# A change to a kernel

A Trainium2 kernel in Tile for eight cores. Each change is traced through the code before it is run; then its result is given, and at the end why.

## The inputs

From the reference program:

~~~python
D_MODEL = 1024
BATCH = 1
SEQ = 256
DEPTH = 1
MLA_HEADS = 8
MLA_Q_LORA = 384
MLA_KV_LORA = 256
MLA_DN = 64
MLA_DR = 32
MLA_DV = 64
ROPE_THETA = 10000.0
Q_BLOCK = 128
SSM_HEADS = 16
SSM_HEAD_DIM = 64
SSM_D_INNER = SSM_HEADS * SSM_HEAD_DIM
SSM_GROUPS = 4
SSM_STATE = 64
SSM_CONV = 5
SSM_CHUNK = 128
SSM_CONV_DIM = SSM_D_INNER + 2 * SSM_GROUPS * SSM_STATE
CNV_CH = 512
CNV_WIDTH = 31
N_EXPERTS = 32
TOP_K = 4
D_FF = 1024
SWIGLU_LIMIT = 7.0
SWIGLU_ALPHA = 1.702
MOE_BLOCK = 128
DN_ALPHA = (2 * DEPTH) ** 0.25
DN_BETA = (8 * DEPTH) ** -0.25
IN_SIZES = (MLA_Q_LORA, MLA_KV_LORA, MLA_DR,
            SSM_D_INNER, SSM_CONV_DIM, 2 * SSM_HEADS,
            CNV_CH, CNV_CH,
            3 * D_MODEL)
N_IN = sum(IN_SIZES)
kernel_name = "hybrid_mla_ssd_conformer_moe_deepnorm"
~~~

The reference program's inputs, by name, type and shape, before any split over the cores:

~~~text
x: bfloat16 [1, 256, 1024]
w_in: bfloat16 [1, 1024, 7360]
b_in: bfloat16 [1, 7360]
mla_q_norm: bfloat16 [1, 384]
mla_kv_norm: bfloat16 [1, 256]
mla_w_uq: bfloat16 [1, 384, 768]
mla_w_ukv: bfloat16 [1, 256, 1024]
w_br_attn: bfloat16 [1, 512, 1024]
ssm_conv_w: bfloat16 [1, 5, 1536]
ssm_conv_b: bfloat16 [1, 1536]
ssm_dt_bias: bfloat16 [1, 2, 16]
ssm_a_log: bfloat16 [1, 2, 16]
ssm_d: bfloat16 [1, 16]
ssm_norm: bfloat16 [1, 1024]
w_br_ssm: bfloat16 [1, 1024, 1024]
cnv_dw_w: bfloat16 [1, 31, 512]
cnv_dw_b: bfloat16 [1, 512]
cnv_ln_g: bfloat16 [1, 512]
cnv_ln_b: bfloat16 [1, 512]
w_br_conv: bfloat16 [1, 512, 1024]
b_br_conv: bfloat16 [1, 1024]
w_out: bfloat16 [1, 1024, 1024]
ln1_g: bfloat16 [1, 1024]
ln1_b: bfloat16 [1, 1024]
router_w: bfloat16 [1, 1024, 32]
router_b: bfloat16 [1, 32]
moe_w_gate_up: bfloat16 [1, 32, 1024, 2048]
moe_b_gate_up: bfloat16 [1, 32, 2048]
moe_w_down: bfloat16 [1, 32, 1024, 1024]
moe_b_down: bfloat16 [1, 32, 1024]
ln2_g: bfloat16 [1, 1024]
ln2_b: bfloat16 [1, 1024]
~~~

## The kernel

This version passes the check below. Parts that the changes do not touch are left out, as marked.

~~~python
import ml_dtypes
import numpy as np
import concourse.bass as bass
from concourse import mybir
BF = mybir.dt.bfloat16
F32 = mybir.dt.float32
H = mybir.dt.float16
I32 = mybir.dt.int32
ALU = mybir.AluOpType
ACT = mybir.ActivationFunctionType
AX = mybir.AxisListType
EIGHT = ("core_a", "core_b", "hbm")
GROUPS = [list(range(8))]
ALPHA = 2.0 ** 0.25
C = 96
def input_shard_spec():
    s = EIGHT
    return {
        "mla_q_norm": (None, s), "mla_kv_norm": (None, s),
        "mla_w_uq": (None, None, s), "mla_w_ukv": (None, None, s),
        "w_br_attn": (None, None, s), "w_br_ssm": (None, None, s), "w_br_conv": (None, None, s),
        "ssm_dt_bias": (None, None, s), "ssm_a_log": (None, None, s), "ssm_d": (None, s), "ssm_norm": (None, s),
        "cnv_dw_w": (None, None, s), "cnv_dw_b": (None, s), "cnv_ln_g": (None, s), "cnv_ln_b": (None, s),
        "b_br_conv": (None, s), "w_out": (None, None, s),
        "moe_w_gate_up": (None, s, None, None), "moe_b_gate_up": (None, s, None),
        "moe_w_down": (None, s, None, None), "moe_b_down": (None, s, None), "ln2_g": (None, s), "ln2_b": (None, s),
    }
def _consts():
    i = np.arange(128)
    cb = np.zeros((128, 896), np.float32)
    cb[:, 0:128] = np.eye(128)
    cb[:, 128:256] = (i[:, None] <= i[None, :])
    cb[:, 256:384] = (i[:, None] >= i[None, :])
    cb[:, 384:512] = (i[:, None] < i[None, :])
    cb[:, 512:640] = i[None, :]
    cb[:, 640:768] = np.where(i[:, None] <= i[None, :], 0.0, -1e30)
    cb[:, 768:896] = np.where(i[:, None] >= i[None, :], 0.0, -1e30)
    cf = np.zeros((128, 128), np.float32)
    pos = (np.arange(256)[:, None] * 10000.0 ** (-np.arange(0, 32, 2) / 32.0)[None, :]).astype(np.float32)
    cos, sin = np.cos(pos), np.sin(pos)
    for t in range(2):
        c, s = cos[t * 128:(t + 1) * 128], sin[t * 128:(t + 1) * 128]
        cf[:, 32 * t:32 * t + 16] = c
        cf[:, 32 * t + 16:32 * t + 32] = c
        cf[:, 64 + 32 * t:64 + 32 * t + 16] = -s
        cf[:, 64 + 32 * t + 16:64 + 32 * t + 32] = s
    return cb.astype(ml_dtypes.bfloat16), cf
def kernel(tc, ins, outs):
    nc = tc.nc
    v, sc, gp, pe, sy = nc.vector, nc.scalar, nc.gpsimd, nc.tensor, nc.sync
    cb_np, cf_np = _consts()
    cb_d, cf_d = nc.inline_tensor(cb_np, name="kconsts_b"), nc.inline_tensor(cf_np, name="kconsts_f")
    pid = sy.partition_id()
# ... lines 54 to 56 left out
    b_in = ins["b_in"]
    def mm(out, l, r, first, last):
        return pe.matmul(out, lhsT=l, rhs=r, start=first, stop=last)
    def gather(out, src):
        with tc.collective(replica_groups=GROUPS, shared_outs=[out[:]], sems=1) as cc:
            (r,) = cc.sems
            inc = cc.remote_dma_broadcast_einops(out[:], src[:], remote_sem=r, repeat="R p f -> S p R f")
            cc.wait_inc(r, inc, acquire=[out[:]])
    def payload(pool, n, name, tag=""):
        snd = pool.tile([128, n], I32, name=name + "s")
        rcv = pool.tile([128, 8, n], I32, name=name + "r", tag=tag or name + "r")
        return snd, rcv
    wp = tc.alloc_tile_pool(name="wp", bufs=2)
    cp = tc.alloc_tile_pool(name="cp", bufs=1)
    pp = tc.alloc_tile_pool(name="pp", bufs=8, space=bass.MemoryType.PSUM)
    def ps(shape, dt=F32, name="ps"):
        return pp.tile(shape, dt, name=name, tag="ps")
    wgu, wdn = {}, {}
    def expert_tiles(e, pool):
        wgu[e] = pool.tile([128, 8, 2048], BF, name=f"wgu{e}", tag="wgu")
        wdn[e] = pool.tile([128, 8, 1024], BF, name=f"wdn{e}", tag="wdn")
    stream = []
    def paced(dst, src):
        d = sy.dma_start(out=dst, in_=src)
        shape = dst.shape
        size, run = 2, 2 * shape[-1]
        for n in shape:
            size *= n
        cost = size / (330e3 if run >= 512 else 180e3)
        k, tot = len(stream) - 1, 0.0
        while k >= 0 and tot < 2.4:
            tot += stream[k][1]
            k -= 1
        if k >= 0:
            tc.add_manual_dep(d.ins, stream[k][0].ins.name,
                              mybir.DependencyInfo(mybir.DependencyClass.Sync, mybir.DependencyReason.DATA),
                              reason="load stream depth")
        stream.append((d, cost))
    def load_gu(e):
        src = ins["moe_w_gate_up"][0, e].rearrange("(k p) n -> p k n", p=128)
        for k in range(8):
            for n in range(2):
                paced(wgu[e][:, k, n * 1024:n * 1024 + 1024], src[:, k, n * 1024:n * 1024 + 1024])
    def load_dn(e):
        src = ins["moe_w_down"][0, e].rearrange("(k p) n -> p k n", p=128)
        for k in range(8):
            paced(wdn[e][:, k, :], src[:, k, :])
    cb = cp.tile([128, 896], BF, name="cb")
    cf = cp.tile([128, 128], F32, name="cf")
    ident = cp.tile([128, 128], F32, name="ident")
    identb, triu, tril, triu_s = (cb[:, 128 * q:128 * q + 128] for q in range(4))
    iota = cb[:, 512:512 + C]
    negu, negl = cb[:, 640:768], cb[:, 768:896]
    onesb = cp.tile([128, 128], BF, name="onesb")
    half = cp.tile([128, 16], F32, name="half")
    lnb = cp.tile([128, 4, 128], F32, name="lnb")
    x1own = cp.tile([128, 2, 128], F32, name="x1own")
    g4w = cp.tile([128, 8, 204], I32, name="g4w")
    g4 = g4w[:].bitcast(BF)
    cst = cp.tile([128, 2, 32], F32, name="cst")
    gbc = cp.tile([128, 16], F32, name="gbc")
    bgu = cp.tile([128, 2048], BF, name="bgu")
    bdn = cp.tile([4, 1024], BF, name="bdn")
    identh = cp.tile([128, 128], H, name="identh")
    pb = tc.alloc_tile_pool(name="pb", bufs=1, side="right")
    p1 = tc.alloc_tile_pool(name="p1", bufs=1)
    def T(shape, dt, name, tag=""):
        return p1.tile(shape, dt, name=name, tag=tag or name)
    def B(shape, dt, name, tag=""):
        return pb.tile(shape, dt, name=name, tag=tag or name)
    sc.preload_act_table_set("natural_log_exp_and_others")
    xsb = T([128, 2, 1024], BF, "xsb", tag="tga")
    xv = ins["x"][0].rearrange("(t p) d -> p t d", p=128)
    sy.dma_start(out=xsb[:, 0, :], in_=xv[:, 0, :])
    sc.dma_start(out=cb[:, 0:128], in_=cb_d[:, 0:128])
    sc.dma_start(out=xsb[:, 1, :], in_=xv[:, 1, :])
    wc = T([128, 8, 96], BF, "wc")
    paced(wc[:, :, 0:48], win[:, :, bass.ds(pid * 48, 48)])
    paced(wc[:, :, 64:96], win[:, :, bass.ds(pid * 32 + 384, 32)])
    vra = T([128, 128], BF, "vra")
    vrb = T([128, 128], BF, "vrb")
    vrc = B([128, 128], BF, "vrc")
    vrd = B([16, 128], BF, "vrd")
    for q in (vra[:], vrb[:], vrc[:]):
        gp.memset(q, 0.0)
    grp_g = pid_g // 2
    grp = pid // 2
    def row(dst, src, eng=None):
        (eng or gp).dma_start(out=dst, in_=src)
    row(vra[0:1, 0:48], b_in[0:1, bass.ds(pid * 48, 48)], sy)
    row(vra[0:1, 64:96], b_in[0:1, bass.ds(pid * 32 + 384, 32)], sy)
    row(vra[1:2, 0:48], ins["mla_q_norm"][0:1, :])
    row(vra[1:2, 64:96], ins["mla_kv_norm"][0:1, :])
    row(vra[2:3, 0:64].rearrange("o (r c) -> o r c", c=32),
        b_in[0:1, 640:5824].rearrange("o (r c) -> o r c", c=2592)[:, :, 0:32])
    row(vra[3:4, 0:4], ins["ssm_dt_bias"][0].rearrange("d h -> (d h)")[None, :])
    row(vra[3:4, 4:8], ins["ssm_a_log"][0].rearrange("d h -> (d h)")[None, :])
    row(vra[3:4, 8:10], ins["ssm_d"][0:1, :])
    sc.dma_start(out=cb[:, 128:896], in_=cb_d[:, 128:896])
# ... lines 156 to 175 left out
    row(vrb[8:9, :].rearrange("o (r c) -> o r c", c=64),
        ins["ssm_conv_b"][0:1, 1024:1536].rearrange("o (r c) -> o r c", c=256)[:, :, bass.ds(grp_g * 64, 64)])
    row(vrb[7:8, :], ins["ssm_conv_b"][0:1, bass.ds(pid_g * 128, 128)])
    wbc = T([128, 8, 128], BF, "wbc", tag="d")
    paced(wbc[:, :, 0:64], win[:, :, bass.ds(grp * 64 + 2720, 64)])
    paced(wbc[:, :, 64:128], win[:, :, bass.ds(grp * 64 + 2976, 64)])
    row(vrb[9:10, :], ins["ssm_norm"][0:1, :], sy)
    row(vrb[10:11, 64:128], ins["cnv_ln_g"][0:1, :], sy)
    row(vrb[11:12, 64:128], ins["cnv_ln_b"][0:1, :], sy)
    row(cf[:], cf_d[:], sy)
    wqk = T([128, 8, 224], BF, "wqk")
    v.memset(wqk[:], 0.0)
    paced(wqk[0:48, :, 0:96], ins["mla_w_uq"][0].rearrange("(r p) f -> p r f", p=48))
    paced(wqk[64:96, :, 96:224], ins["mla_w_ukv"][0].rearrange("(r p) f -> p r f", p=32))
    wz = T([128, 8, 128], BF, "wz", tag="e")
    paced(wz[:], win[:, :, bass.ds(pid * 128 + 672, 128)])
    wg = B([128, 8, 3, 128], BF, "wg", tag="f")
    for j in range(3):
        paced(wg[:, :, j, :], win[:, :, bass.ds(pid * 128 + 4288 + 1024 * j, 128)])
    wb = B([128, 8, 128], BF, "wb")
    paced(wb[0:64], ins["w_br_attn"][0].rearrange("(r p) f -> p r f", p=64))
# ... lines 197 to 201 left out
    xown = B([128, 2, 128], BF, "xown")
    paced(xown[:], xv[:, :, bass.ds(pid * 128, 128)])
    rwv = ins["router_w"][0].rearrange("(r p) e -> p r e", p=128)
    rwb = B([128, 8, 32], BF, "rwb")
    paced(rwb[:], rwv)
    rwo = B([128, 32], BF, "rwo")
    paced(rwo[:], ins["router_w"][0][bass.ds(pid * 128, 128), :])
    row(vrc[3:4, :], ins["b_br_conv"][0:1, :], sy)
    row(vrc[0:3, :], b_in[0:1, 4288:7360].rearrange("o (r c) -> (o r) c", c=1024)[:, bass.ds(pid * 128, 128)], sy)
    row(vrc[4:5, :], ins["ln1_g"][0:1, bass.ds(pid * 128, 128)], sy)
    row(vrc[5:6, :], ins["ln1_b"][0:1, bass.ds(pid * 128, 128)], sy)
    row(vrc[6:7, :], ins["ln2_g"][0:1, :], sy)
    row(vrc[7:8, :], ins["ln2_b"][0:1, :], sy)
    row(vrc[8:9, 0:32], ins["router_b"][0:1, :], sy)
    row(vrd[0:8, :], ins["ln1_g"][0].rearrange("(r p) -> r p", p=128), sy)
    row(vrd[8:16, :], ins["ln1_b"][0].rearrange("(r p) -> r p", p=128), sy)
    v.memset(bgu[:], 0.0)
    for e in range(2):
        expert_tiles(e, wp)
        load_gu(e)
        load_dn(e)
    row(bgu[0:4, :], ins["moe_b_gate_up"][0], sy)
    row(bdn[:], ins["moe_b_down"][0], sy)
    def bcast(out, vr_, r, c0, n, first, last):
        return mm(out, identb[:, r:r + 1].to_broadcast([128, 128]), vr_[:, c0:c0 + n], first, last)
    def colbias(out, vr_, r, c0, m, n, first, last):
        return mm(out, vr_[:, c0:c0 + m], identb[:, r:r + 1].to_broadcast([128, n]), first, last)
    v.memset(onesb[:], 1.0)
    v.memset(half[:], -0.5)
    v.memset(wc[:, :, 48:64], 0.0)
    v.tensor_copy(out=identh[:], in_=identb)
    ii = T([128, 64], BF, "ii")
    v.tensor_copy(out=ii[0:64, :], in_=identb[0:64, 0:64])
    v.tensor_copy(out=ii[64:128, :], in_=identb[64:128, 64:128])
    order1 = tc.manual_schedule(engines={mybir.EngineType.PE})
    order1.__enter__()
    xT = T([128, 8, 256], BF, "xT")
    for h in range(2):
        px = ps([128, 4, 256], BF)
# ... lines 241 to 246 left out
        else:
            sc.copy(out=xT[:, 4:8, :], in_=px[:])
    def proj(w, m=128, last=True):
        o = ps([128, 256])
        for k in range(8):
            mm(o[0:m, :], w(k), xT[:, k, :], k == 0, last and k == 7)
        return o
# ... lines 254 to 262 left out
    sc.activation(out=csq[:], in_=pc[0:96, :], func=ACT.Square, bias=va[0:96, 0:1])
# ... lines 264 to 282 left out
    sc.activation(out=nA[:], in_=dtb[:, 4:8], func=ACT.Exp)
# ... lines 284 to 292 left out
    sc.activation(out=dneg[:], in_=dneg[:], func=ACT.Exp)
    sc.activation(out=dneg[:], in_=dneg[:], func=ACT.Ln, bias=1.0)
# ... lines 295 to 300 left out
    sc.activation(out=ldt[:], in_=dt[:], func=ACT.Ln)
    abc = T([128, 2, 4, 128], H, "abc")
    gp.tensor_copy(out=abc[:].rearrange("p a b c -> p (a b) c"),
                   in_=av[:].rearrange("p a b -> p (a b)").unsqueeze(2).to_broadcast([128, 8, 128]))
    def rstd(dst, src, mul, eps):
        n = dst.shape[1]
        v.tensor_scalar(out=dst, in0=src, scalar1=mul, scalar2=eps, op0=ALU.mult, op1=ALU.add)
        gp.tensor_tensor(out=dst, in0=dst, in1=half[:, 0:n], op=ALU.pow)
    pay1w, g1w = payload(pb, 130, "pay1")
# ... lines 310 to 326 left out
    gp.tensor_scalar(out=vrh[:], in0=vrb[:], scalar1=0.5, scalar2=None, op0=ALU.mult)
    def pre_conv(w, brow, name):
        o = proj(w)
        u = T([128, 260], H, name)
        gp.memset(u[:, 0:2], 0.0)
        gp.memset(u[:, 258:260], 0.0)
        sc.activation(out=u[:, 2:258], in_=o[:], func=ACT.Identity, bias=vc[:, brow:brow + 1])
        return u
    uxs = pre_conv(lambda k: wxs[:, k, :], 1, "uxs")
    ubc = pre_conv(lambda k: wbc[:, k, :], 2, "ubc")
    th = p1.tile([128, 256], F32, name="th", tag="slt", bufs=2)
    sc.activation(out=th[:], in_=pg[:], func=ACT.Tanh, bias=vh[:, 4:5], scale=0.5)
# ... lines 339 to 357 left out
    E = T([128, 2, 2, 384], F32, "E", tag="tga")
# ... lines 359 to 391 left out
    sinb = cf[:, 64:128].rearrange("p (t c) -> p t c", t=2)
    def rope(dst, src, name):
        ra = T([128, 2, 32], F32, "ra" + name)
        rb = T([128, 2, 32], F32, "rb" + name)
        v.tensor_tensor(out=ra[:], in0=src, in1=cosb, op=ALU.mult)
        v.tensor_tensor(out=rb[:, :, 0:16], in0=src[:, :, 16:32], in1=sinb[:, :, 0:16], op=ALU.mult)
        v.tensor_tensor(out=rb[:, :, 16:32], in0=src[:, :, 0:16], in1=sinb[:, :, 16:32], op=ALU.mult)
        v.tensor_tensor(out=dst, in0=ra[:], in1=rb[:], op=ALU.add)
# ... lines 400 to 414 left out
    sc.copy(out=qk[:, 0:2, 0:64], in_=pq[:, :, 0:64])
# ... lines 416 to 424 left out
    sc.activation(out=tbc[:], in_=pbc[:], func=ACT.Tanh)
# ... lines 426 to 431 left out
    txs = p1.tile([128, 256], F32, name="txs", tag="slt", bufs=2)
    sc.activation(out=txs[:], in_=pxs[:], func=ACT.Tanh)
# ... lines 434 to 448 left out
    for t in range(2):
        tt = slice(t, t + 1)
        v.tensor_reduce(out=nmx[:, tt], in_=psc[t][:], axis=AX.X, op=ALU.max, negate=True)
        v.tensor_tensor(out=nmx[:, tt], in0=nmx[:, tt], in1=rq[:, tt], op=ALU.mult)
        sc.activation(out=pr[:, t, :], in_=psc[t][:], func=ACT.Exp, bias=nmx[:, tt], scale=rq[:, tt], accum_out=sm[:, tt])
    pG = ps([128, 2, 256], name="pG")
    for t in range(2):
        mm(pG[:, t, :], bcT[:, 0, t * 128:(t + 1) * 128], bcT[:, 1, :], True, True)
    M = T([128, 2, 2, 256], BF, "M", tag="c")
# ... lines 458 to 460 left out
    for t in range(2):
        pe.transpose(out=pxt[:, t, :], in_=xs[:, t * 128:(t + 1) * 128], identity=identh[:])
    xst = T([128, 2, 128], H, "xst")
    sc.copy(out=xst[:], in_=pxt[:])
    for t in range(2):
        tt = slice(t, t + 1)
        v.reciprocal(out=sm[:, tt], in_=sm[:, tt])
        v.tensor_scalar(out=dgs[:, t, :], in0=identh[:], scalar1=sm[:, tt], scalar2=None, op0=ALU.mult)
        for kt in range(2):
            mm(ppt[:, kt, t * 128:(t + 1) * 128], pr[:, t, kt * 128:(kt + 1) * 128], dgs[:, t, :], True, True)
    pT = T([128, 2, 256], H, "pT")
    v.tensor_copy(out=pT[:, 0, :], in_=ppt[:, 0, :])
    sc.copy(out=pT[:, 1, :], in_=ppt[:, 1, :])
    pz = proj(lambda k: wz[:, k, :], last=False)
    colbias(pz[:], vrb, 0, 0, 128, 256, False, True)
    sz = T([128, 256], F32, "sz")
    tz = p1.tile([128, 256], F32, name="tz", tag="slt", bufs=2)
    sc.activation(out=tz[:], in_=pz[:], func=ACT.Tanh, scale=0.5)
    v.scalar_tensor_tensor(out=sz[:], in0=tz[:], scalar=1.0, in1=pz[:], op0=ALU.add, op1=ALU.mult)
    pY = ps([128, 256], name="pY")
# ... lines 481 to 489 left out
    sc.activation(out=ysq[:], in_=y1[:], func=ACT.Square)
# ... lines 491 to 498 left out
    sc.copy(out=pay1h[0:64, :], in_=pO[:])
# ... lines 500 to 502 left out
    rc = T([128, 2], F32, "rc")
    rstd(rc[:], mv[:, :, 1], 1.0, 1e-5)
    un = T([128, 2, 64], H, "un")
    for t in range(2):
        v.tensor_scalar(out=un[:, t, :], in0=u2[:, t, :], scalar1=mv[:, t, 0:1], scalar2=rc[:, t:t + 1], op0=ALU.subtract, op1=ALU.mult)
    put = ps([128, 2, 128], H)
    for t in range(2):
        pe.transpose(out=put[64:128, t, :], in_=un[:, t, :], identity=identh[:])
    hi = slice(64, 128)
    ct = p1.tile([128, 256], F32, name="ct", tag="slt", bufs=2)
    ch = T([128, 256], F32, "ch")
    putv = put[hi].rearrange("p a b -> p (a b)")
    sc.activation(out=ct[hi], in_=putv, func=ACT.Tanh, scale=vh[hi, 10:11], bias=vh[hi, 11:12])
    v.tensor_scalar(out=ch[hi], in0=putv, scalar1=vh[hi, 10:11], scalar2=vh[hi, 11:12], op0=ALU.mult, op1=ALU.add)
    v.scalar_tensor_tensor(out=pay1h[hi, :], in0=ct[hi], scalar=1.0, in1=ch[hi], op0=ALU.add, op1=ALU.mult)
    gt = B([128, 2, 3, 128], F32, "gt")
    for t in range(2):
        pgt = ps([128, 384])
        for k in range(8):
            mm(pgt[:], xT[:, k, t * 128:(t + 1) * 128], wg[:, k, :, :].rearrange("p a b -> p (a b)"), k == 0, False)
        for j in range(3):
            bcast(pgt[:, 128 * j:128 * j + 128], vrc, j, 0, 128, False, j == 2)
        sc.activation(out=gt[:, t, :, :].rearrange("p a b -> p (a b)"), in_=pgt[:], func=ACT.Tanh, scale=0.5)
    plb = ps([128, 512])
    for j in range(4):
        bcast(plb[:, 128 * j:128 * j + 128], vrc, 4 + j, 0, 128, True, True)
    sc.copy(out=lnb[:].rearrange("p a b -> p (a b)"), in_=plb[:])
    v.tensor_copy(out=ident[:], in_=identb)
    pgb = ps([128, 144], BF)
    pe.transpose(out=pgb[:, 0:16], in_=vrd[:], identity=identb[0:16, 0:16])
    pe.transpose(out=pgb[:, 16:144], in_=vrc[:], identity=identb)
    v.tensor_copy(out=gbc[:], in_=pgb[:, 0:16])
    gown = B([128, 1], F32, "gown")
    v.tensor_copy(out=gown[:], in_=pgb[:, 20:21])
    rwa = B([128, 8, 32], F32, "rwa")
    v.tensor_copy(out=rwa[:], in_=rwb[:])
    gwo = B([128, 32], F32, "gwo")
    v.tensor_scalar(out=gwo[:], in0=rwo[:], scalar1=gown[:], scalar2=None, op0=ALU.mult)
    pcs = ps([128, 2, 32])
    for q in range(2):
        for r in range(8):
            mm(pcs[:, q, :], gbc[:, 8 * q + r:8 * q + r + 1].to_broadcast([128, 128]), rwa[:, r, :], r == 0, q == 0 and r == 7)
    bcast(pcs[:, 1, :], vrc, 8, 0, 32, False, True)
    v.tensor_copy(out=cst[:], in_=pcs[:])
    order1.__exit__(None, None, None)
    p1.release()
    w3 = tc.alloc_tile_pool(name="w3", bufs=1, reuse_waits="tile")
    expert_tiles(2, w3)
    load_gu(2)
    load_dn(2)
    with tc.collective(replica_groups=GROUPS, shared_outs=[g1w[:], g1h[:]], sems=2) as cc:
        r1, r2 = cc.sems
        i1 = cc.remote_dma_broadcast_einops(g1w[:], pay1w[:], remote_sem=r1, repeat="R p f -> S p R f")
        i2 = cc.remote_dma_broadcast_einops(g1h[:], pay1h[:], remote_sem=r2, repeat="R p f -> S p R f")
        cc.wait_inc(r1, i1, acquire=[g1w[:]])
        cc.wait_inc(r2, i2, acquire=[g1h[:]])
    rsum = B([128, 4, 2], F32, "rsum")
    g1s = g1w[:, :, 128:130].bitcast(F32)
    v.tensor_tensor(out=rsum[:], in0=g1s[:, 0:8:2, :], in1=g1s[:, 1:8:2, :], op=ALU.add)
    rs = B([128, 8], F32, "rs")
    rstd(rs[:], rsum[:].rearrange("p a b -> p (a b)"), 1.0 / 256, 4e-6)
    pA = ps([128, 2, 128], name="pA")
    pC = ps([128, 2, 128], name="pC")
    pS = [ps([128, 4, 128], name="pS") for _ in range(2)]
    for t in range(2):
        tt = slice(t * 128, (t + 1) * 128)
        for r in range(8):
            mm(pS[t][:, r // 2, :], g1[:, r, tt], wbs[:, r, :], r % 2 == 0, r % 2 == 1)
    for t in range(2):
        tt = slice(t * 128, (t + 1) * 128)
        for r in range(8):
            mm(pA[:, t, :], g1h[0:64, r, tt], wb[0:64, r, :], r == 0, r == 7)
    for t in range(2):
        tt = slice(t * 128, (t + 1) * 128)
        for r in range(8):
            mm(pC[:, t, :], g1h[64:128, r, tt], wb[64:128, r, :], r == 0, False)
# ... lines 579 to 585 left out
        sc.activation(out=ms1[:, g, :], in_=pS[1][:, g, :], func=ACT.Copy, scale=rs[:, 2 * g + 1:2 * g + 2])
# ... lines 587 to 590 left out
    gp.tensor_tensor(out=mS[:, 1, :], in0=ms1[:, 0, :], in1=ms1[:, 1, :], op=ALU.add)
    v.scalar_tensor_tensor(out=mA[:], in0=gt[:, :, 0, :], scalar=1.0, in1=pA[:], op0=ALU.add, op1=ALU.mult)
    v.scalar_tensor_tensor(out=mC[:], in0=gt[:, :, 2, :], scalar=1.0, in1=pC[:], op0=ALU.add, op1=ALU.mult)
    v.tensor_tensor(out=mA[:], in0=mA[:], in1=mC[:], op=ALU.add)
    v.scalar_tensor_tensor(out=mS[:], in0=gt[:, :, 1, :], scalar=1.0, in1=mS[:], op0=ALU.add, op1=ALU.mult)
    mb = B([128, 2, 128], H, "mb")
    v.tensor_tensor(out=mb[:], in0=mA[:], in1=mS[:], op=ALU.add)
    pmt = ps([128, 256], H)
    for t in range(2):
        pe.transpose(out=pmt[:, t * 128:(t + 1) * 128], in_=mb[:, t, :], identity=identh[:])
    pay2 = B([128, 256], H, "pay2")
    v.tensor_scalar(out=pay2[:], in0=pmt[:], scalar1=0.5, scalar2=None, op0=ALU.mult)
    g2 = B([128, 8, 256], H, "g2", tag="f")
    gather(g2, pay2)
    pm = ps([128, 2, 128], name="pm")
    for t in range(2):
        for r in range(8):
            mm(pm[:, t, :], g2[:, r, t * 128:(t + 1) * 128], wo[:, r, :], r == 0, r == 7)
    rx = x1own
    v.scalar_tensor_tensor(out=rx[:], in0=xown[:], scalar=ALPHA, in1=pm[:], op0=ALU.mult, op1=ALU.add)
    pay4w = pb.tile([128, 204], I32, name="pay4w")
    pxo = ps([128, 256])
    for t in range(2):
        pe.transpose(out=pxo[:, t * 128:(t + 1) * 128], in_=rx[:, t, :], identity=ident[:])
    rT = B([128, 256], F32, "rT")
    sc.copy(out=rT[:], in_=pxo[:])
    gp.tensor_copy(out=pay4w[:, 0:128].bitcast(BF), in_=rx[:].rearrange("p a b -> p (a b)"))
    for t in range(2):
        v.bn_stats(out=pay4w[:, 192 + 6 * t:198 + 6 * t].bitcast(F32), in_=rx[:, t, :])
    plg = ps([128, 2, 32])
    for t in range(2):
        mm(plg[:, t, :], rT[:, t * 128:(t + 1) * 128], gwo[:], True, True)
    v.tensor_copy(out=pay4w[:, 128:192].bitcast(F32), in_=plg[:].rearrange("p a b -> p (a b)"))
    gather(g4w, pay4w)
    pb.release()
    expert_tiles(3, wp)
    load_gu(3)
    load_dn(3)
    p2 = tc.alloc_tile_pool(name="p2", bufs=1, side="right", reuse_waits="tile")
    T = lambda shape, dt, name, tag="": p2.tile(shape, dt, name=name, tag=tag or name)
    def stats(got, tag):
        m = T([128, 2, 2], F32, "lnm" + tag)
        for t in range(2):
            v.bn_aggr(out=m[:, t, :], in_=got[:, :, 6 * t:6 * t + 6])
        s_ = T([128, 2], F32, "lns" + tag)
        rstd(s_[:], m[:, :, 1], 1.0, 1e-5)
        return m, s_
    def affine(r, dst, gi):
        v.tensor_tensor(out=r[:], in0=r[:], in1=lnb[:, gi, :].unsqueeze(1).to_broadcast([128, 2, 128]), op=ALU.mult)
        v.tensor_tensor(out=dst[:], in0=r[:], in1=lnb[:, gi + 1, :].unsqueeze(1).to_broadcast([128, 2, 128]), op=ALU.add)
    mu, s1 = stats(g4w[:, :, 192:204].bitcast(F32), "1")
# ... lines 642 to 652 left out
        sc.activation(out=x1n[:, :, t, :], in_=g4[:, :, t * 128:(t + 1) * 128], func=ACT.Identity, scale=s1[:, t:t + 1], bias=nmu[:, 1, t:t + 1])
# ... lines 654 to 660 left out
    G = T([128, 2, 4], F32, "G")
# ... lines 662 to 667 left out
        sc.activation(out=e4[:, t, :], in_=m8[:, t, 0:4], func=ACT.Exp, bias=nm0[:, t:t + 1], accum_out=se[:, t:t + 1])
# ... lines 669 to 672 left out
        sc.activation(out=G[:, t, :], in_=own[:, t, :], func=ACT.Exp, bias=nm0[:, t:t + 1])
# ... lines 674 to 690 left out
    hb = tc.alloc_tile_pool(name="hb", bufs=2, side="right")
    def gather_tokens(es, r):
        n = len(es)
        S = hb.tile([128, 2, n, C], H, name=f"S{n}", tag="S", bufs=1)
        SG = hb.tile([128, 2, n, C], H, name=f"SG{n}", tag="SG", bufs=1)
        xg = hb.tile([128, 8, n, C], H, name=f"xg{n}", tag="xg", bufs=1)
        for t in range(2):
            for i, e in enumerate(es):
                if r == 0:
                    v.tensor_scalar(out=S[:, t, i], in0=iota, scalar1=pos[:, t, e:e + 1], scalar2=None, op0=ALU.is_equal)
                else:
                    v.tensor_scalar(out=S[:, t, i], in0=iota, scalar1=float(r * C), scalar2=pos[:, t, e:e + 1], op0=ALU.add, op1=ALU.is_equal)
        for k in range(8):
            o = ps([128, n, C], name="oxg")
            for t in range(2):
                mm(o[:].rearrange("p a b -> p (a b)"), x1n[:, k, t, :], S[:, t].rearrange("p a b -> p (a b)"), t == 0, t == 1)
            if k % 2 == 0:
                v.tensor_scalar(out=xg[:, k], in0=o[:], scalar1=gbc[:, k:k + 1], scalar2=gbc[:, 8 + k:9 + k], op0=ALU.mult, op1=ALU.add)
            else:
                sc.activation(out=xg[:, k], in_=o[:], func=ACT.Identity, scale=gbc[:, k:k + 1], bias=gbc[:, 8 + k:9 + k])
        GT = []
        for i, e in enumerate(es):
            for t in range(2):
                v.tensor_scalar(out=SG[:, t, i], in0=S[:, t, i], scalar1=G[:, t, e:e + 1], scalar2=None, op0=ALU.mult)
            g_ = hb.tile([C, 256], H, name=f"GT{n}", bufs=n)
            og = ps([C, 256], H, name="og")
            for t in range(2):
                pe.transpose(out=og[:, t * 128:(t + 1) * 128], in_=SG[:, t, i], identity=identh[:])
            v.tensor_copy(out=g_[:], in_=og[:])
            GT.append(g_)
        return [xg[:, :, i, :] for i in range(n)], GT
    def expert(e, r, xg, wgu_, wdn_):
        yb = hb.tile([C, 1024], BF, name="yb", tag=f"yb{r > 0}", bufs=1 if r else 4)
        h_ = hb.tile([128, 8, C], BF, name="h_")
        for q in range(2):
            pgu = [ps([128, 4, C], name="pgu") for _ in range(2)]
            for i in range(2):
                for j in range(4):
                    c0 = 1024 * i + 128 * (4 * q + j)
                    for k in range(8):
                        mm(pgu[i][:, j, :], wgu_[:, k, c0:c0 + 128], xg[:, k, :], k == 0, False)
                    mm(pgu[i][:, j, :], bgu[:, c0:c0 + 128], identb[:, e:e + 1].to_broadcast([128, C]), False, True)
            g_ = hb.tile([128, 4, C], BF, name="g_")
            u_ = hb.tile([128, 4, C], BF, name="u_")
            t_ = hb.tile([128, 4, C], BF, name="t_")
            v.tensor_scalar(out=g_[:], in0=pgu[0][:], scalar1=7.0, scalar2=0.5, op0=ALU.min, op1=ALU.mult)
            sc.activation(out=t_[:], in_=g_[:], func=ACT.Tanh, scale=1.702)
            v.tensor_scalar(out=u_[:], in0=pgu[1][:], scalar1=7.0, scalar2=-7.0, op0=ALU.min, op1=ALU.max)
            v.scalar_tensor_tensor(out=u_[:], in0=u_[:], scalar=1.0, in1=g_[:], op0=ALU.add, op1=ALU.mult)
            v.scalar_tensor_tensor(out=h_[:, 4 * q:4 * q + 4, :], in0=t_[:], scalar=1.0, in1=u_[:], op0=ALU.add, op1=ALU.mult)
        py = [ps([C, 512], name="py") for _ in range(2)]
        for j in range(8):
            for n in range(2):
                mm(py[n][:], h_[:, j, :], wdn_[:, j, n * 512:(n + 1) * 512], j == 0, j == 7)
        v.tensor_copy(out=yb[:, 0:512], in_=py[0][:])
        sc.copy(out=yb[:, 512:1024], in_=py[1][:])
        return yb
    XG, GTs0 = gather_tokens(range(4), 0)
# ... lines 749 to 752 left out
    v.tensor_copy(out=G4[:], in_=pg4[:])
    ovf = T([128, 2, 1024], BF, "ovf", tag="big1")
    for t in range(2):
        for n in range(2):
            o = ps([128, 512], name="ob")
            mm(o[:], G4[:, t * 128:(t + 1) * 128], bdn[:, n * 512:(n + 1) * 512], True, True)
            if n == 0:
                v.tensor_copy(out=ovf[:, t, n * 512:(n + 1) * 512], in_=o[:])
            else:
                sc.copy(out=ovf[:, t, n * 512:(n + 1) * 512], in_=o[:])
    for t in range(2):
        v.tensor_scalar(out=x1own[:, t, :], in0=x1own[:, t, :], scalar1=mu[:, t, 0:1], scalar2=s1[:, t:t + 1], op0=ALU.subtract, op1=ALU.mult)
    affine(x1own, x1own, 0)
    GTs, ybs = [], []
    for e in range(4):
        xg, GT = XG[e], GTs0[e]
        GTs.append(GT)
        ybs.append(expert(e, 0, xg, wgu[e], wdn[e]))
    with tc.If(most > C):
        for e in range(4):
            expert_tiles(4, w3)
            for k in range(8):
                sy.dma_start(out=wgu[4][:, k, :], in_=ins["moe_w_gate_up"][0, e, k * 128:(k + 1) * 128, :])
                sy.dma_start(out=wdn[4][:, k, :], in_=ins["moe_w_down"][0, e, k * 128:(k + 1) * 128, :])
            for r in range(1, -(-256 // C)):
                (xg,), (GT,) = gather_tokens([e], r)
                yb = expert(e, r, xg, wgu[4], wdn[4])
                for t in range(2):
                    for n in range(2):
                        o = ps([128, 512], name="oo")
                        mm(o[:], GT[:, t * 128:(t + 1) * 128], yb[:, n * 512:(n + 1) * 512], True, True)
                        sl = ovf[:, t, n * 512:(n + 1) * 512]
                        v.tensor_tensor(out=sl, in0=sl, in1=o[:], op=ALU.add)
    pay5 = T([128, 8, 2, 128], BF, "pay5", tag="big0")
    for t in range(2):
        for n in range(2):
            o = ps([128, 512], name="oc")
            tt = slice(t * 128, (t + 1) * 128)
            cc_ = slice(n * 512, (n + 1) * 512)
            mm(o[:], identb, ovf[:, t, cc_], True, False)
            for e in range(4):
                mm(o[:], GTs[e][:, tt], ybs[e][:, cc_], False, e == 3)
            dst = pay5[:, 4 * n:4 * n + 4, t, :]
            ov = o[:].rearrange("p (a b) -> p a b", a=4)
            if n == 0:
                v.tensor_copy(out=dst, in_=ov)
            else:
                sc.copy(out=dst, in_=ov)
    g5 = T([128, 8, 256], BF, "g5")
    with tc.collective(replica_groups=GROUPS, shared_outs=[g5[:]], sems=1) as cc:
        (r_,) = cc.sems
        inc = cc.remote_dma_broadcast_einops(g5[:], pay5[:].rearrange("p a b c -> p a (b c)"), remote_sem=r_, rearrange="R P S F -> S P R F")
        cc.wait_inc(r_, inc, acquire=[g5[:]])
    pr5 = ps([128, 256], name="pr5")
    for r in range(8):
        mm(pr5[:], identb, g5[:, r, :], r == 0, r == 7)
    r2 = T([128, 2, 128], F32, "r2")
    v.scalar_tensor_tensor(out=r2[:], in0=x1own[:], scalar=ALPHA, in1=pr5[:].rearrange("p (a b) -> p a b", a=2), op0=ALU.mult, op1=ALU.add)
    ob = T([128, 2, 128], BF, "ob")
    payn = T([128, 2, 6], F32, "payn")
    for t in range(2):
        v.bn_stats(out=payn[:, t, :], in_=r2[:, t, :])
    gn = T([128, 8, 12], F32, "gn")
    gather(gn, payn[:].rearrange("p a b -> p (a b)"))
    m2, s2 = stats(gn[:], "2")
    for t in range(2):
        v.tensor_scalar(out=r2[:, t, :], in0=r2[:, t, :], scalar1=m2[:, t, 0:1], scalar2=s2[:, t:t + 1], op0=ALU.subtract, op1=ALU.mult)
    affine(r2, ob, 2)
    of = T([128, 8, 2, 128], BF, "of", tag="big1")
    gather(of[:].rearrange("p a b c -> p a (b c)"), ob[:].rearrange("p a b -> p (a b)"))
    ov = outs[0][0].rearrange("(t p) (r c) -> p r t c", p=128, r=8)
    for t in range(2):
        sy.dma_start(out=ov[:, :, t, :], in_=of[:, :, t, :])
    for p in (hb, p2, w3, pp, cp, wp):
        p.release()
~~~

## The check

Each version is built for the chip and then run in the instruction-level simulator with its race detector on. The run must end, and the outputs must be finite and agree with the reference within bounds. A version can fail by a data race, a semaphore race, a deadlock, NaN or inf, wrong values, a read of memory that it has not written, or a refusal by the build. The simulator fills memory that was never written with NaN and refuses most reads of bytes that still belong to an earlier tile. Tile gives a tile its slot at its first write; tiles of one tag take their slots in the order in which the code first writes them, while other ready work may be reordered; a deadlock over slots is found when the kernel is built.

## Change 1, to the kernel above

~~~diff
--- before.py
+++ after.py
@@ -23,7 +23,7 @@
         "cnv_dw_w": (None, None, s), "cnv_dw_b": (None, s), "cnv_ln_g": (None, s), "cnv_ln_b": (None, s),
         "b_br_conv": (None, s), "w_out": (None, None, s),
         "moe_w_gate_up": (None, s, None, None), "moe_b_gate_up": (None, s, None),
-        "moe_w_down": (None, s, None, None), "moe_b_down": (None, s, None), "ln2_g": (None, s), "ln2_b": (None, s),
+        "moe_w_down": (None, s, None, None), "moe_b_down": (None, s, None),
     }
 def _consts():
     i = np.arange(128)
@@ -69,8 +69,13 @@
     wp = tc.alloc_tile_pool(name="wp", bufs=2)
     cp = tc.alloc_tile_pool(name="cp", bufs=1)
     pp = tc.alloc_tile_pool(name="pp", bufs=8, space=bass.MemoryType.PSUM)
-    def ps(shape, dt=F32, name="ps"):
-        return pp.tile(shape, dt, name=name, tag="ps")
+    psum = [pp]
+    def ps(shape, dt=F32, name="ps", tag="ps"):
+        return psum[-1].tile(shape, dt, name=name, tag=tag)
+    def warm(n, l, r):
+        o = ps([128, 512], name="warm")
+        for _ in range(n):
+            mm(o[:], l, r, True, True)
     wgu, wdn = {}, {}
     def expert_tiles(e, pool):
         wgu[e] = pool.tile([128, 8, 2048], BF, name=f"wgu{e}", tag="wgu")
@@ -97,6 +102,8 @@
         for k in range(8):
             for n in range(2):
                 paced(wgu[e][:, k, n * 1024:n * 1024 + 1024], src[:, k, n * 1024:n * 1024 + 1024])
+                if later:
+                    row(*later.pop(0), sy)
     def load_dn(e):
         src = ins["moe_w_down"][0, e].rearrange("(k p) n -> p k n", p=128)
         for k in range(8):
@@ -109,7 +116,8 @@
     negu, negl = cb[:, 640:768], cb[:, 768:896]
     onesb = cp.tile([128, 128], BF, name="onesb")
     half = cp.tile([128, 16], F32, name="half")
-    lnb = cp.tile([128, 4, 128], F32, name="lnb")
+    lnb = cp.tile([128, 2, 128], F32, name="lnb")
+    vrd = cp.tile([32, 128], BF, name="vrd")
     x1own = cp.tile([128, 2, 128], F32, name="x1own")
     g4w = cp.tile([128, 8, 204], I32, name="g4w")
     g4 = g4w[:].bitcast(BF)
@@ -136,7 +144,6 @@
     vra = T([128, 128], BF, "vra")
     vrb = T([128, 128], BF, "vrb")
     vrc = B([128, 128], BF, "vrc")
-    vrd = B([16, 128], BF, "vrd")
     for q in (vra[:], vrb[:], vrc[:]):
         gp.memset(q, 0.0)
     grp_g = pid_g // 2
@@ -189,6 +196,8 @@
     paced(wqk[64:96, :, 96:224], ins["mla_w_ukv"][0].rearrange("(r p) f -> p r f", p=32))
     wz = T([128, 8, 128], BF, "wz", tag="e")
     paced(wz[:], win[:, :, bass.ds(pid * 128 + 672, 128)])
+    row(vrc[0:3, :], b_in[0:1, 4288:7360].rearrange("o (r c) -> (o r) c", c=1024)[:, bass.ds(pid * 128, 128)], sy)
+    row(vrc[3:4, :], ins["b_br_conv"][0:1, :], sy)
     wg = B([128, 8, 3, 128], BF, "wg", tag="f")
     for j in range(3):
         paced(wg[:, :, j, :], win[:, :, bass.ds(pid * 128 + 4288 + 1024 * j, 128)])
@@ -206,24 +215,24 @@
     paced(rwb[:], rwv)
     rwo = B([128, 32], BF, "rwo")
     paced(rwo[:], ins["router_w"][0][bass.ds(pid * 128, 128), :])
-    row(vrc[3:4, :], ins["b_br_conv"][0:1, :], sy)
-    row(vrc[0:3, :], b_in[0:1, 4288:7360].rearrange("o (r c) -> (o r) c", c=1024)[:, bass.ds(pid * 128, 128)], sy)
-    row(vrc[4:5, :], ins["ln1_g"][0:1, bass.ds(pid * 128, 128)], sy)
-    row(vrc[5:6, :], ins["ln1_b"][0:1, bass.ds(pid * 128, 128)], sy)
-    row(vrc[6:7, :], ins["ln2_g"][0:1, :], sy)
-    row(vrc[7:8, :], ins["ln2_b"][0:1, :], sy)
-    row(vrc[8:9, 0:32], ins["router_b"][0:1, :], sy)
-    row(vrd[0:8, :], ins["ln1_g"][0].rearrange("(r p) -> r p", p=128), sy)
-    row(vrd[8:16, :], ins["ln1_b"][0].rearrange("(r p) -> r p", p=128), sy)
+    later = [(vrc[4:5, :], ins["ln1_g"][0:1, bass.ds(pid * 128, 128)]),
+             (vrc[5:6, :], ins["ln1_b"][0:1, bass.ds(pid * 128, 128)]),
+             (vrc[8:9, 0:32], ins["router_b"][0:1, :]),
+             (vrd[0:8, :], ins["ln1_g"][0].rearrange("(r p) -> r p", p=128)),
+             (vrd[8:16, :], ins["ln1_b"][0].rearrange("(r p) -> r p", p=128)),
+             (vrd[16:24, :], ins["ln2_g"][0].rearrange("(r p) -> r p", p=128)),
+             (vrd[24:32, :], ins["ln2_b"][0].rearrange("(r p) -> r p", p=128)),
+             (bgu[0:4, :], ins["moe_b_gate_up"][0]),
+             (bdn[:], ins["moe_b_down"][0])]
     v.memset(bgu[:], 0.0)
     for e in range(2):
         expert_tiles(e, wp)
         load_gu(e)
         load_dn(e)
-    row(bgu[0:4, :], ins["moe_b_gate_up"][0], sy)
-    row(bdn[:], ins["moe_b_down"][0], sy)
     def bcast(out, vr_, r, c0, n, first, last):
         return mm(out, identb[:, r:r + 1].to_broadcast([128, 128]), vr_[:, c0:c0 + n], first, last)
+    def bcast_k(out, vr_, r):
+        return mm(out, identb[0:32, r:r + 1].to_broadcast([32, 128]), vr_[:, :], True, True)
     def colbias(out, vr_, r, c0, m, n, first, last):
         return mm(out, vr_[:, c0:c0 + m], identb[:, r:r + 1].to_broadcast([128, n]), first, last)
     v.memset(onesb[:], 1.0)
@@ -462,6 +471,15 @@
         pe.transpose(out=pxt[:, t, :], in_=xs[:, t * 128:(t + 1) * 128], identity=identh[:])
     xst = T([128, 2, 128], H, "xst")
     sc.copy(out=xst[:], in_=pxt[:])
+    gt = B([128, 2, 3, 128], F32, "gt")
+    def gates(t):
+        pgt = ps([128, 384])
+        for k in range(8):
+            mm(pgt[:], xT[:, k, t * 128:(t + 1) * 128], wg[:, k, :, :].rearrange("p a b -> p (a b)"), k == 0, False)
+        for j in range(3):
+            bcast(pgt[:, 128 * j:128 * j + 128], vrc, j, 0, 128, False, j == 2)
+        sc.activation(out=gt[:, t, :, :].rearrange("p a b -> p (a b)"), in_=pgt[:], func=ACT.Tanh, scale=0.5)
+    gates(0)
     for t in range(2):
         tt = slice(t, t + 1)
         v.reciprocal(out=sm[:, tt], in_=sm[:, tt])
@@ -515,35 +533,7 @@
     sc.activation(out=ct[hi], in_=putv, func=ACT.Tanh, scale=vh[hi, 10:11], bias=vh[hi, 11:12])
     v.tensor_scalar(out=ch[hi], in0=putv, scalar1=vh[hi, 10:11], scalar2=vh[hi, 11:12], op0=ALU.mult, op1=ALU.add)
     v.scalar_tensor_tensor(out=pay1h[hi, :], in0=ct[hi], scalar=1.0, in1=ch[hi], op0=ALU.add, op1=ALU.mult)
-    gt = B([128, 2, 3, 128], F32, "gt")
-    for t in range(2):
-        pgt = ps([128, 384])
-        for k in range(8):
-            mm(pgt[:], xT[:, k, t * 128:(t + 1) * 128], wg[:, k, :, :].rearrange("p a b -> p (a b)"), k == 0, False)
-        for j in range(3):
-            bcast(pgt[:, 128 * j:128 * j + 128], vrc, j, 0, 128, False, j == 2)
-        sc.activation(out=gt[:, t, :, :].rearrange("p a b -> p (a b)"), in_=pgt[:], func=ACT.Tanh, scale=0.5)
-    plb = ps([128, 512])
-    for j in range(4):
-        bcast(plb[:, 128 * j:128 * j + 128], vrc, 4 + j, 0, 128, True, True)
-    sc.copy(out=lnb[:].rearrange("p a b -> p (a b)"), in_=plb[:])
-    v.tensor_copy(out=ident[:], in_=identb)
-    pgb = ps([128, 144], BF)
-    pe.transpose(out=pgb[:, 0:16], in_=vrd[:], identity=identb[0:16, 0:16])
-    pe.transpose(out=pgb[:, 16:144], in_=vrc[:], identity=identb)
-    v.tensor_copy(out=gbc[:], in_=pgb[:, 0:16])
-    gown = B([128, 1], F32, "gown")
-    v.tensor_copy(out=gown[:], in_=pgb[:, 20:21])
-    rwa = B([128, 8, 32], F32, "rwa")
-    v.tensor_copy(out=rwa[:], in_=rwb[:])
-    gwo = B([128, 32], F32, "gwo")
-    v.tensor_scalar(out=gwo[:], in0=rwo[:], scalar1=gown[:], scalar2=None, op0=ALU.mult)
-    pcs = ps([128, 2, 32])
-    for q in range(2):
-        for r in range(8):
-            mm(pcs[:, q, :], gbc[:, 8 * q + r:8 * q + r + 1].to_broadcast([128, 128]), rwa[:, r, :], r == 0, q == 0 and r == 7)
-    bcast(pcs[:, 1, :], vrc, 8, 0, 32, False, True)
-    v.tensor_copy(out=cst[:], in_=pcs[:])
+    gates(1)
     order1.__exit__(None, None, None)
     p1.release()
     w3 = tc.alloc_tile_pool(name="w3", bufs=1, reuse_waits="tile")
@@ -555,12 +545,14 @@
         i1 = cc.remote_dma_broadcast_einops(g1w[:], pay1w[:], remote_sem=r1, repeat="R p f -> S p R f")
         i2 = cc.remote_dma_broadcast_einops(g1h[:], pay1h[:], remote_sem=r2, repeat="R p f -> S p R f")
         cc.wait_inc(r1, i1, acquire=[g1w[:]])
+        rsum = B([128, 4, 2], F32, "rsum")
+        g1s = g1w[:, :, 128:130].bitcast(F32)
+        v.tensor_tensor(out=rsum[:], in0=g1s[:, 0:8:2, :], in1=g1s[:, 1:8:2, :], op=ALU.add)
+        rs = B([128, 8], F32, "rs")
+        rstd(rs[:], rsum[:].rearrange("p a b -> p (a b)"), 1.0 / 256, 4e-6)
         cc.wait_inc(r2, i2, acquire=[g1h[:]])
-    rsum = B([128, 4, 2], F32, "rsum")
-    g1s = g1w[:, :, 128:130].bitcast(F32)
-    v.tensor_tensor(out=rsum[:], in0=g1s[:, 0:8:2, :], in1=g1s[:, 1:8:2, :], op=ALU.add)
-    rs = B([128, 8], F32, "rs")
-    rstd(rs[:], rsum[:].rearrange("p a b -> p (a b)"), 1.0 / 256, 4e-6)
+    order2 = tc.manual_schedule(engines={mybir.EngineType.PE})
+    order2.__enter__()
     pA = ps([128, 2, 128], name="pA")
     pC = ps([128, 2, 128], name="pC")
     pS = [ps([128, 4, 128], name="pS") for _ in range(2)]
@@ -602,6 +594,27 @@
     v.tensor_scalar(out=pay2[:], in0=pmt[:], scalar1=0.5, scalar2=None, op0=ALU.mult)
     g2 = B([128, 8, 256], H, "g2", tag="f")
     gather(g2, pay2)
+    plb = ps([128, 512])
+    for j in range(2):
+        bcast(plb[:, 128 * j:128 * j + 128], vrc, 4 + j, 0, 128, True, True)
+    sc.copy(out=lnb[:].rearrange("p a b -> p (a b)"), in_=plb[:, 0:256])
+    v.tensor_copy(out=ident[:], in_=identb)
+    pgb = ps([128, 144], BF)
+    pe.transpose(out=pgb[:, 0:16], in_=vrd[0:16, :], identity=identb[0:16, 0:16])
+    pe.transpose(out=pgb[:, 16:144], in_=vrc[:], identity=identb)
+    v.tensor_copy(out=gbc[:], in_=pgb[:, 0:16])
+    gown = B([128, 1], F32, "gown")
+    v.tensor_copy(out=gown[:], in_=pgb[:, 20:21])
+    rwa = B([128, 8, 32], F32, "rwa")
+    v.tensor_copy(out=rwa[:], in_=rwb[:])
+    gwo = B([128, 32], F32, "gwo")
+    v.tensor_scalar(out=gwo[:], in0=rwo[:], scalar1=gown[:], scalar2=None, op0=ALU.mult)
+    pcs = ps([128, 2, 32])
+    for q in range(2):
+        for r in range(8):
+            mm(pcs[:, q, :], gbc[:, 8 * q + r:8 * q + r + 1].to_broadcast([128, 128]), rwa[:, r, :], r == 0, q == 0 and r == 7)
+    bcast(pcs[:, 1, :], vrc, 8, 0, 32, False, True)
+    v.tensor_copy(out=cst[:], in_=pcs[:])
     pm = ps([128, 2, 128], name="pm")
     for t in range(2):
         for r in range(8):
@@ -622,6 +635,8 @@
         mm(plg[:, t, :], rT[:, t * 128:(t + 1) * 128], gwo[:], True, True)
     v.tensor_copy(out=pay4w[:, 128:192].bitcast(F32), in_=plg[:].rearrange("p a b -> p (a b)"))
     gather(g4w, pay4w)
+    warm(11, g4[:, 0, 0:128], g4[:, 1:3, 0:256])
+    order2.__exit__(None, None, None)
     pb.release()
     expert_tiles(3, wp)
     load_gu(3)
@@ -692,8 +707,7 @@
     def gather_tokens(es, r):
         n = len(es)
         S = hb.tile([128, 2, n, C], H, name=f"S{n}", tag="S", bufs=1)
-        SG = hb.tile([128, 2, n, C], H, name=f"SG{n}", tag="SG", bufs=1)
-        xg = hb.tile([128, 8, n, C], H, name=f"xg{n}", tag="xg", bufs=1)
+        xg = hb.tile([128, 8, n, C], H, name="xg", bufs=1) if r == 0 else T([128, 8, n, C], H, "xg1", tag="g5")
         for t in range(2):
             for i, e in enumerate(es):
                 if r == 0:
@@ -710,17 +724,18 @@
                 sc.activation(out=xg[:, k], in_=o[:], func=ACT.Identity, scale=gbc[:, k:k + 1], bias=gbc[:, 8 + k:9 + k])
         GT = []
         for i, e in enumerate(es):
+            SG = hb.tile([128, 2, C], H, name="SG")
             for t in range(2):
-                v.tensor_scalar(out=SG[:, t, i], in0=S[:, t, i], scalar1=G[:, t, e:e + 1], scalar2=None, op0=ALU.mult)
+                v.tensor_scalar(out=SG[:, t], in0=S[:, t, i], scalar1=G[:, t, e:e + 1], scalar2=None, op0=ALU.mult)
             g_ = hb.tile([C, 256], H, name=f"GT{n}", bufs=n)
             og = ps([C, 256], H, name="og")
             for t in range(2):
-                pe.transpose(out=og[:, t * 128:(t + 1) * 128], in_=SG[:, t, i], identity=identh[:])
+                pe.transpose(out=og[:, t * 128:(t + 1) * 128], in_=SG[:, t], identity=identh[:])
             v.tensor_copy(out=g_[:], in_=og[:])
             GT.append(g_)
         return [xg[:, :, i, :] for i in range(n)], GT
     def expert(e, r, xg, wgu_, wdn_):
-        yb = hb.tile([C, 1024], BF, name="yb", tag=f"yb{r > 0}", bufs=1 if r else 4)
+        yb = hb.tile([C, 1024], BF, name="yb", tag=f"yb{r > 0}", bufs=1 if r else 3)
         h_ = hb.tile([128, 8, C], BF, name="h_")
         for q in range(2):
             pgu = [ps([128, 4, C], name="pgu") for _ in range(2)]
@@ -763,11 +778,16 @@
     for t in range(2):
         v.tensor_scalar(out=x1own[:, t, :], in0=x1own[:, t, :], scalar1=mu[:, t, 0:1], scalar2=s1[:, t:t + 1], op0=ALU.subtract, op1=ALU.mult)
     affine(x1own, x1own, 0)
-    GTs, ybs = [], []
-    for e in range(4):
-        xg, GT = XG[e], GTs0[e]
-        GTs.append(GT)
-        ybs.append(expert(e, 0, xg, wgu[e], wdn[e]))
+    pp.release()
+    psum.append(tc.alloc_tile_pool(name="pp2", bufs=4, space=bass.MemoryType.PSUM, reuse_waits="tile"))
+    gb2 = T([128, 2, 1024], H, "gb2")
+    for q in range(2):
+        for n in range(2):
+            o = ps([128, 512], name="ogb")
+            for r in range(4):
+                bcast_k(o[:, 128 * r:128 * r + 128], vrd, 16 + 8 * q + 4 * n + r)
+            v.tensor_copy(out=gb2[:, q, 512 * n:512 * n + 512], in_=o[:])
+    ybs = [expert(e, 0, XG[e], wgu[e], wdn[e]) for e in range(3)]
     with tc.If(most > C):
         for e in range(4):
             expert_tiles(4, w3)
@@ -783,21 +803,29 @@
                         mm(o[:], GT[:, t * 128:(t + 1) * 128], yb[:, n * 512:(n + 1) * 512], True, True)
                         sl = ovf[:, t, n * 512:(n + 1) * 512]
                         v.tensor_tensor(out=sl, in0=sl, in1=o[:], op=ALU.add)
+    oc = [[ps([128, 512], name="oc", tag="oc") for n in range(2)] for t in range(2)]
+    def combine(e, first, last):
+        for t in range(2):
+            for n in range(2):
+                if e < 0:
+                    mm(oc[t][n][:], identb, ovf[:, t, n * 512:(n + 1) * 512], first, last)
+                else:
+                    mm(oc[t][n][:], GTs0[e][:, t * 128:(t + 1) * 128], ybs[e][:, n * 512:(n + 1) * 512], first, last)
+    combine(-1, True, False)
+    for e in range(3):
+        combine(e, False, False)
+    ybs.append(expert(3, 0, XG[3], wgu[3], wdn[3]))
+    combine(3, False, True)
     pay5 = T([128, 8, 2, 128], BF, "pay5", tag="big0")
     for t in range(2):
         for n in range(2):
-            o = ps([128, 512], name="oc")
-            tt = slice(t * 128, (t + 1) * 128)
-            cc_ = slice(n * 512, (n + 1) * 512)
-            mm(o[:], identb, ovf[:, t, cc_], True, False)
-            for e in range(4):
-                mm(o[:], GTs[e][:, tt], ybs[e][:, cc_], False, e == 3)
             dst = pay5[:, 4 * n:4 * n + 4, t, :]
-            ov = o[:].rearrange("p (a b) -> p a b", a=4)
+            ov = oc[t][n][:].rearrange("p (a b) -> p a b", a=4)
             if n == 0:
                 v.tensor_copy(out=dst, in_=ov)
             else:
                 sc.copy(out=dst, in_=ov)
+    warm(6, identb, gb2[:, 0, 0:512])
     g5 = T([128, 8, 256], BF, "g5")
     with tc.collective(replica_groups=GROUPS, shared_outs=[g5[:]], sems=1) as cc:
         (r_,) = cc.sems
@@ -808,20 +836,32 @@
         mm(pr5[:], identb, g5[:, r, :], r == 0, r == 7)
     r2 = T([128, 2, 128], F32, "r2")
     v.scalar_tensor_tensor(out=r2[:], in0=x1own[:], scalar=ALPHA, in1=pr5[:].rearrange("p (a b) -> p a b", a=2), op0=ALU.mult, op1=ALU.add)
-    ob = T([128, 2, 128], BF, "ob")
     payn = T([128, 2, 6], F32, "payn")
+    payr = T([128, 2, 128], H, "payr")
     for t in range(2):
         v.bn_stats(out=payn[:, t, :], in_=r2[:, t, :])
+    sc.copy(out=payr[:], in_=r2[:])
     gn = T([128, 8, 12], F32, "gn")
-    gather(gn, payn[:].rearrange("p a b -> p (a b)"))
-    m2, s2 = stats(gn[:], "2")
-    for t in range(2):
-        v.tensor_scalar(out=r2[:, t, :], in0=r2[:, t, :], scalar1=m2[:, t, 0:1], scalar2=s2[:, t:t + 1], op0=ALU.subtract, op1=ALU.mult)
-    affine(r2, ob, 2)
-    of = T([128, 8, 2, 128], BF, "of", tag="big1")
-    gather(of[:].rearrange("p a b c -> p a (b c)"), ob[:].rearrange("p a b -> p (a b)"))
-    ov = outs[0][0].rearrange("(t p) (r c) -> p r t c", p=128, r=8)
-    for t in range(2):
-        sy.dma_start(out=ov[:, :, t, :], in_=of[:, :, t, :])
-    for p in (hb, p2, w3, pp, cp, wp):
+    of = T([128, 8, 2, 128], H, "of", tag="big1")
+    with tc.collective(replica_groups=GROUPS, shared_outs=[gn[:], of[:]], sems=2) as cc:
+        r1_, r2_ = cc.sems
+        i1 = cc.remote_dma_broadcast_einops(gn[:], payn[:].rearrange("p a b -> p (a b)"), remote_sem=r1_, repeat="R p f -> S p R f")
+        i2 = cc.remote_dma_broadcast_einops(of[:].rearrange("p a b c -> p a (b c)"), payr[:].rearrange("p a b -> p (a b)"),
+                                            remote_sem=r2_, repeat="R p f -> S p R f")
+        cc.wait_inc(r1_, i1, acquire=[gn[:]])
+        m2, s2 = stats(gn[:], "2")
+        cc.wait_inc(r2_, i2, acquire=[of[:]])
+    outb = T([128, 2, 1024], BF, "outb", tag="g5")
+    z = T([128, 2, 1024], H, "z", tag="big0")
+    nm2 = T([128, 2], F32, "nm2")
+    v.scalar_tensor_tensor(out=nm2[:], in0=m2[:, :, 0], scalar=-1.0, in1=s2[:], op0=ALU.mult, op1=ALU.mult)
+    ov = outs[0][0].rearrange("(t p) d -> t p d", p=128)
+    zv = [z[:, t, :].rearrange("p (r c) -> p r c", r=8) for t in range(2)]
+    v.tensor_scalar(out=zv[0], in0=of[:, :, 0, :], scalar1=m2[:, 0, 0:1], scalar2=s2[:, 0:1], op0=ALU.subtract, op1=ALU.mult)
+    sc.activation(out=zv[1], in_=of[:, :, 1, :], func=ACT.Identity, scale=s2[:, 1:2], bias=nm2[:, 1:2])
+    for t in range(2):
+        v.tensor_tensor(out=z[:, t, :], in0=z[:, t, :], in1=gb2[:, 0, :], op=ALU.mult)
+        v.tensor_tensor(out=outb[:, t, :], in0=z[:, t, :], in1=gb2[:, 1, :], op=ALU.add)
+        sy.dma_start(out=ov[t], in_=outb[:, t, :])
+    for p in (hb, p2, w3, psum[-1], cp, wp):
         p.release()
~~~

### Trace

1. Hunks in order.
- The `ln2_g`/`ln2_b` shard specs go, so both arrive whole.
- `ps` draws from `psum[-1]` and takes a tag; `warm` is new.
- `load_gu` pops `later`. `lnb` shrinks to two rows. `vrd` moves to `cp` with 32 rows. The `vrc` rows are reordered, and rows 6 and 7 are dropped.
- `bcast_k` is new.
- `gates(0)` moves earlier in the PE order.
- The lnb/pgb/pcs block moves behind `gather(g2, pay2)`.
- `rsum`/`rs` move between the two waits. A second PE manual schedule is added, with 11 warm matmuls.
- `xg1` borrows tag g5, `SG` becomes per expert, and `yb` has three slots.
- `pp` is released for `pp2` with tags ps and oc. `gb2` is new, expert 3 moves behind the If, and there are four open accumulators.
- The tail gathers raw `r2` in fp16 with the stats and normalises all columns locally.

2. `later`: is it bound when `load_gu` runs? The list is assigned before `for e in range(2)`. Its nine entries pop on trips (k,n) = (0,0), (0,1), ... (4,0) of expert 0; trips 9 to 15 and experts 1 to 3 find it empty. `row(*later.pop(0), sy)` passes dst, src and engine. `v.memset(bgu[:], 0.0)` is coded before the pop that loads `bgu[0:4]`, so the load follows the zeroing.

3. `vrd`: rows 0–7, 8–15, 16–23 and 24–31 are each loaded, so all 32 are written. `pe.transpose(... in_=vrd[0:16, :], identity=identb[0:16, 0:16])` reads the first 16. `bcast_k` takes K=32 from partition 0 and selects row 16+8q+4n+r. For q=0,n=0,r=0 that is row 16, which holds gamma 0–127. For q=0,n=1,r=2 it is row 22, gamma 768–895, landing at 512+256. For q=1,n=1,r=3 it is row 31, the last of beta. The columns agree.

4. `vrc`: does a removed row leave a hole? `gp.memset` zeroes all 128 rows. Rows 0–3 and 8 are loaded, and rows 4 and 5 feed `lnb`. `gown` reads pgb column 20 = 16+4, still ln1 gamma. `affine` is called only with gi=0, so lnb rows 0 and 1 suffice. `bcast` reads full columns, but every `later` pop is coded before `gates(0)`, so the dependency points backward.

5. `gates(0)`: its `pgt` now comes before the first write of `ppt`. `pgt` is written by matmuls on `xT`, `wg` and `vrc` and released by a Tanh; nothing later on PE is needed. Lines 458 to 460 are left out, but no printed tile held here waits for later PE work.

6. The moved block: `gbc`, `cst`, `ident` and `lnb` now get written after the `g2` gather. Outside the moved block, their first printed readers are `pe.transpose(... rx ... identity=ident[:])`, `affine(x1own, x1own, 0)`, and `gather_tokens` for `gbc`; `gwo` is read at `plg`. All come after. Lines 579 to 585 and 587 to 590 are left out. `rwb`, `rwo` and `vrc` stay until `pb.release()`.

7. Collective 1: `rsum` reads `g1w` after `cc.wait_inc(r1, i1, acquire=[g1w[:]])`, and `g1h` is a different tile with its own semaphore r2. Each wait counts only its own transfer, so neither can be met by the other's increments.

8. `order2`: PE order is pS, pA, pC, pmt, plb, pgb, pcs, pm, pxo, plg, warm. pgb is copied before pcs needs `gbc`. pm needs g2, which needs pay2, which needs pmt, earlier in the list. warm needs g4w, hence plg, also earlier. There is no cycle. Warm's rhs `g4[:, 1:3, 0:256]` is 2×256 = 512 columns into one 2 KiB bank; the first 256 bf16 of each row are the 128 words of `rx`, all received and finite. Output and operand differ in dimension count but not in element count. Nothing reads the tile.

9. PSUM: pp2 has four ps and four oc banks, 8 in all, which is the Trainium skill's PSUM page's count per partition. `expert` takes two pgu per q and two py, each released by V or ACT. Four slots suffice, also inside the If. With `reuse_waits="tile"` each new tile waits only for the users of old ones on its own bank. `ps` returns pp2 tiles only after the append.

10. Do the four open accumulators clear each other? That page says a `first_mm` clears bits over its own 2 KiB bank. Each oc is 512 fp32, one whole bank. `combine(-1, True, False)` starts each, experts 0–2 add, and expert 3's pgu/py `start` flags fall in other banks. `combine(3, False, True)` finishes. The If's update of `ovf` is coded before `combine(-1)`.

11. `yb` slots: experts 0, 1 and 2 fill three. Expert 3 needs the slot of `ybs[0]`, released by combine(0), which does not need expert 3. Had combine(0) needed expert 3's `yb` there would be a cycle; it does not. `GTs0` has four slots. The If overwrites w3's weights after expert 2; expert 3 uses wp's.

12. `XG` must survive the If for expert 3. `xg1` is in tag g5, not in "xg", so it does. Can a peer's g5 write hit xg1? `g5` is a shared out in the same slot; the collective's ready signal, which peers wait for, follows the tile's availability. `xg1` needs 1536 B of a 4096 B slot. `outb` takes that slot after the pr5 reads, `z` takes big0 after pay5's send, and `of` takes big1 after the combine reads `ovf`.

13. SBUF, late phase, bytes per partition. wp 98304, w3 49152, cp 18688. hb: 1536+6144+768+2048+512+6144+2048+3072+4608 = 26880. Visible p2: four 4096 slots plus r2 1024, payr 512, gn 384, payn 64 and six tiles of 32, making 18560. That sums to 211584 of about 208 KiB. The change itself is cp −768, hb −2816, p2 +4128, so +544. Tiles in the left-out lines take the rest, so the total cannot be closed; by their printed shapes the named ones (G4, m8, own and the like) look like about 770.

14. Tail values: m2 and s2 are per token over eight 128-column groups. `zv[0]` applies (x−m)·s and ACT applies x·s + nm2 with nm2 = −m·s, which is equal. `of[:, :, t, :]` is block r, column c, matching `(r c)`. `gb2` multiplies by gamma and adds beta. fp16 holds `r2` with finer steps than the bf16 output. The output view `t p d` matches `outb[:, t, :]`. `wait_inc(r2_)` precedes reading `of`.

15. `warm(6, identb, gb2[:, 0, 0:512])` mixes bf16 with fp16, as the expert matmul mixes `wgu_` with `xg`. gb2 is fully written before it.

16. Weighing: no race, cycle or unwritten read is found. The riskiest new access is expert 3's `yb` in the slot of `ybs[0]`, closed by the `combine(e, False, False)` loop, which does not need expert 3. The remaining doubt is the few hundred bytes of SBUF left. The forecast is a pass.

Verdict before the run: it passes the check (chance of passing: 77 in 100).

### Result

The version passed the check.

## Why change 1 passed

A near version deadlocked:

~~~text
concourse.bass_interp.DeadlockException: Deadlock detected!
Tile xg1_1745 (needed by I-1725, BassTileConditionalBlock from kernel.py::791) is waiting for a slot of tag 'xg' of pool 'hb' (bufs=1); all of that tag's slots are held by xg4_1043.
If the tiles on a line above must be live at the same time, raise bufs= for their tag or give some of them another tag.
Core 0, ins I-3738, InstMatmult from kernel.py::59 deadlocked waiting for instruction I-3724, InstTensorTensor from kernel.py::805 to complete in instruction I-3738
Core 0, ins I-3739, InstMatmult from kernel.py::59 deadlocked waiting for instruction I-3727, InstTensorTensor from kernel.py::805 to complete in instruction I-3739
[cut]
~~~

From that version to this one:

~~~diff
--- before.py
+++ after.py
@@ -708,5 +708,5 @@
         n = len(es)
         S = hb.tile([128, 2, n, C], H, name=f"S{n}", tag="S", bufs=1)
-        xg = hb.tile([128, 8, n, C], H, name=f"xg{n}", tag="xg", bufs=1)
+        xg = hb.tile([128, 8, n, C], H, name="xg", bufs=1) if r == 0 else T([128, 8, n, C], H, "xg1", tag="g5")
         for t in range(2):
             for i, e in enumerate(es):
~~~

The riskiest point is the one activation tile that must live across the If. `XG` is written before it, in pool `hb`, tag "xg", with one buffer. The change computes only `range(3)` before `tc.If(most > C)` and calls `expert(3, 0, XG[3], wgu[3], wdn[3])` after it, so this tile is released only after the If. Inside the If, `gather_tokens([e], r)` needs another activation tile.

In the near version that tile took the same tag. The message says so: `xg1_1745`, needed by the conditional block I-1725, waits for tag 'xg' (bufs=1), held by `xg4_1043`. Expert 3 is coded behind the block, and the block waited for expert 3's operand to be freed. The later Matmult and TensorTensor lines are likely consequences of this; the output is cut.

Here `T([128, 8, n, C], H, "xg1", tag="g5")` places the inner tile in `p2`. It needs 1536 B of a 4096 B slot, and the slot's other users, `g5` and `outb`, are written after the If. In the earlier kernel the shared tag was safe because all four experts ran before the If.

The deciding rule, that tiles of one tag share its slots and a slot frees only after its holder's last access, is Tile's; the message shows it at work, with the tag's only slot still held by `xg4_1043`.

On a chip. No chip run of this version is shown, and a pass in the simulator leaves that open.

The trace in hindsight. The forecast was right. Step 12 decided it: `XG` must survive the If, and the inner tile sits in tag g5. Step 11 closed the same question for `yb`.

Step 13 has one false phrase, "by their printed shapes": the tiles G4, m8 and own are created in left-out lines, so their shapes are not printed, and "about 770" is a guess. Its printed sums recount correctly: 18688, 26880, 18560, 211584 and +544. The pass settles that the total fits.

Steps 5 and 6 rested partly on left-out lines. Step 12's ready signal rested on builder behaviour that the code does not show.

To carry over. When work is moved behind an If, check each tile it still reads: if the arm allocates from the same tag and that tag has no spare slot, the arm waits for work that comes after it.
